# A change to a kernel

A Trainium2 kernel in raw Bass. Each change is traced through the code before it is run; then its result is given, and at the end why.

## The inputs

From the reference program:

~~~python
D_MODEL = 1024
BATCH = 1
SEQ = 256
DEPTH = 2
GRID_W = 64
N_MIXERS = 4
GROUP_WIDTH = D_MODEL // N_MIXERS
HEAD_DIM = 64
Q_BLOCK = 128
EPS = 1e-6
NA_HEADS = GROUP_WIDTH // HEAD_DIM
NA_WIN_ROWS = 8
NA_WIN_COLS = 16
DIFF_HEADS = GROUP_WIDTH // HEAD_DIM
DIFF_QK_DIM = HEAD_DIM // 2
DIFF_V_DIM = HEAD_DIM
GQA_HEADS = GROUP_WIDTH // HEAD_DIM
GQA_KV_HEADS = GQA_HEADS // 2
ROPE_THETA = 10000.0
MLA_HEADS = GROUP_WIDTH // HEAD_DIM
MLA_Q_LORA = GROUP_WIDTH
MLA_KV_LORA = GROUP_WIDTH // 2
MLA_NOPE_DIM = HEAD_DIM
MLA_ROPE_DIM = HEAD_DIM // 2
MLA_V_DIM = HEAD_DIM
D_FF = -(-8 * D_MODEL // (3 * 256)) * 256
IN_SIZES = (
    NA_HEADS * HEAD_DIM, NA_HEADS * HEAD_DIM, NA_HEADS * HEAD_DIM,
    DIFF_HEADS * 2 * DIFF_QK_DIM, DIFF_HEADS * 2 * DIFF_QK_DIM, DIFF_HEADS * DIFF_V_DIM,
    GQA_HEADS * HEAD_DIM, GQA_KV_HEADS * HEAD_DIM, GQA_KV_HEADS * HEAD_DIM,
    MLA_Q_LORA, MLA_KV_LORA, MLA_ROPE_DIM,
)
IN_WIDTH = sum(IN_SIZES)
DEPTH_2 = 4
def setup_inputs(seed=0):
    out = dict(first_inputs(seed))
    for name, value in second_inputs(seed + 1).items():
        if name != "x":
            out[name + "_2"] = value
    return out
def setup_inputs(seed=0):
    import zlib
    import numpy as np
    out = dict(_drawn_inputs(seed))
    spreads = {}
    factors = {'diff_lambda_q2': 3.355,
     'gqa_q_norm': 6.953,
     'gqa_k_norm': 6.639,
     'mla_q_norm': 5.989,
     'mla_kv_norm': 3.4,
     'nsa_q_norm_2': 8.0,
     'nsa_k_norm_2': 8.0,
     'conv_dw_b_2': 6.227,
     'conv_ln_g_2': 4.341,
     'conv_ln_b_2': 8.0,
     'moba_q_norm_2': 8.0,
     'moba_k_norm_2': 8.0}
    for name, (base, spread) in spreads.items():
        noise = np.random.default_rng([zlib.crc32(name.encode()), seed]).standard_normal(out[name].shape)
        drawn = base * np.exp(spread * noise) if base else spread * noise
        out[name] = __import__('jax').numpy.asarray(drawn.astype(out[name].dtype))
    for name, factor in factors.items():
        out[name] = (out[name] * factor).astype(out[name].dtype)
    return out
~~~

## The kernel

This version passes the check below. Parts that the changes do not touch are left out, as marked.

~~~python
import math
from contextlib import ExitStack
import numpy as np
import concourse.bass as bass
from concourse import mybir
F32 = mybir.dt.float32
F32R = mybir.dt.float32r
I32 = mybir.dt.int32
ALU = mybir.AluOpType
ACT = mybir.ActivationFunctionType
AX_X = mybir.AxisListType.X
P = 128
S, D = 256, 1024
TT = S // P
KT = D // P
# ... lines 16 to 19 left out
PK = 4
SLOTS = 4
GRID = 64
NA_H = DF_H = GQ_H = ML_H = 4
HD = 64
# ... lines 25 to 31 left out
CH_B = 512
NSA_IN = 2584
CMP_L, CMP_STRIDE, N_CMP, GROUPS = 32, 16, 15, 2
# ... lines 35 to 44 stand in the diff
QUAD = 32
LAGS = 8
PADDED = S + TAPS + 2
SHIFTED = S + 4 * (LAGS - 1)
LAYERS = [("A", 0), ("A", 1), ("nsa", 0), ("sb", 1), ("conv", 2), ("moba", 3)]
def rope_tables(pos, width):
# ... lines 51 to 57 left out
def constant_tables():
# ... lines 59 to 61 left out
    row, col = t // GRID, t % GRID
    both = {"ident": np.eye(P), "ones": np.ones((P, P))}
# ... lines 64 to 80 left out
        "before": tiles(np.where(t[:, None] < t[None, :], 0.0, NEG))[:, np.r_[0:S, S + P:2 * S]],
# ... lines 82 to 89 left out
    at, where = 0, {}
# ... lines 91 to 96 left out
        self.index, self.slot, self.parts = index, slot, parts
        self.floats = sum(kt * n for _, kt, n, _ in parts)
        self.before = -1
        self.landed = 0
# ... lines 101 to 108 left out
    def add(self, parts, ring=SLOTS):
        p = Piece(len(self.pieces), (len(self.pieces) - self.ring_start) % ring, parts)
        p.before = self.holder.get(p.slot, -1)
        self.slot_count[p.slot] = self.slot_count.get(p.slot, 0) + 16 * len(parts)
        p.landed = self.slot_count[p.slot]
# ... lines 114 to 121 left out
        self.chunks, self.out, self.gain, self.layer, self.post = chunks, out, gain, layer, post
        self.order = None
# ... lines 124 to 126 left out
        self.before = None
        self.row, self.l, self.uq, self.ukv, self.cmp = row, l, uq, ukv, cmp
        self.variant, self.first, self.n, self.per, self.ups, self.downs, self.kt = variant, first, n, per, ups, downs, kt
def add_gemm(plan, w, k_rows, width, out, order=None, between=None):
    chunks = []
    kt_all = k_rows // P
    for n0 in (range(0, width, W) if order is None else [W * c for c in order]):
        n = min(W, width - n0)
        pieces = []
        for k0 in range(0, kt_all, PK):
            kt = min(PK, kt_all - k0)
# ... lines 138 to 151 left out
def make_plan(A):
# ... lines 153 to 163 left out
    for index, (kind, l) in enumerate(LAYERS):
        if kind == "A":
            norm(8 * l, index, ("post_mix_norm", l))
            latent = []
            def up_projections():
                latent.append(plan.add([(0, 2, 384, ("rows", A["mla_w_uq"][l], 0, 0))]))
                latent.append(plan.add([(0, 1, 512, ("rows", A["mla_w_ukv"][l], 0, 0))]))
            g1 = add_gemm(plan, A["w_in"][l], D, A_IN, "proj", (4, 3, 2, 1, 0), {2: up_projections})
# ... lines 172 to 185 stand in the diff
            first = len(plan.pieces)
            n = FF_A // CH_A
            gu, down = A["ffn_w_gate_up"][l], A["ffn_w_down"][l]
# ... lines 189 to 200 left out
                                        "act_hi": n, "act_lo": n, "tile_done": 2, "y_sq": 2 * TT, "x_written": 2 * TT}))
        else:
            width = {"nsa": NSA_IN, "sb": 3 * D, "conv": 2 * D, "moba": 3 * D}[kind]
# ... lines 204 to 285 left out
        yield i, list(range(2, ph.n - 1))
    yield None, [ph.n - 1]
SEMS = ["x_landed", "const_landed", "second_landed", "vec_landed", "vec_later_landed", "row_landed", "na_landed", "post_landed",
# ... lines 289 to 295 stand in the diff
    plan, phases = make_plan(A)
    with ExitStack() as ctx:
        def sb(name, shape, dt=F32):
            return ctx.enter_context(nc.sbuf_tensor(name, shape, dt))
        def ps(name, shape):
            return ctx.enter_context(nc.psum_tensor(name, shape, F32))
        sem = {name: ctx.enter_context(nc.semaphore(name)) for name in SEMS}
# ... lines 303 to 309 left out
        hT_hi = sb("hT_hi", [P, KT, S], F32R)
        hT_lo = sb("hT_lo", [P, KT, S], F32R)
        proj = sb("proj", [P, TT, 3 * D])
        tiles = sb("tiles", [P, 20, S])
        prob = sb("prob", [P, 4, TT, S])
        probT = sb("probT", [P, 2, TT * S])
        aux_hi = sb("aux_hi", [P, PK * S], F32R)
        aux_lo = sb("aux_lo", [P, PK * S], F32R)
        both = sb("both", [P, where_both["ones"][1]])
# ... lines 319 to 331 left out
        subln = first_rows[:, 12 * HD:14 * HD].rearrange("p (l c) -> p l c", l=2)
        lam_rows = first_rows[:, 14 * HD:18 * HD].rearrange("p (l c) -> p l c", l=2)
        small = sb("small", [P, 224])
        norm_rstd = small[:, 184:186]
        newton = small[:, 152:184]
        ss = small[:, 2:34]
        rstd = small[:, 34:66]
        mx = small[:, 66:74]
        nmx = small[:, 74:82]
        den = small[:, 82:90]
        rec = small[:, 90:98]
        lam = small[:, 98:104]
# ... lines 344 to 349 stand in the diff
        def norm_bank(j):
            return (tr, up)[j // 2][:, j % 2, :]
        def sum_bank(ph, i, t):
            if ph.out in ("proj", "gated"):
                return acc[:, 2 * (i % 2) + t, :]
# ... lines 355 to 357 left out
        accT = acc[:, :, :].rearrange("p b (k s) -> p (b k) s", k=2)
# ... lines 359 to 367 left out
        ident = cb("ident")
# ... lines 369 to 388 left out
        def f32(ap):
            return ap.bitcast(F32)
        def col(name):
            return A_COLS[name]
        def bc(ap, shape):
            return ap.broadcast_to(shape)
# ... lines 395 to 399 left out
        for l in range(2):
            heads = gq_gain[:, l, :].rearrange("p (h c) -> p h c", c=HD)
# ... lines 402 to 417 left out
        def unit(q, k, outs, bias=None, scale=1.0, gate=None, pair=None, causal=False):
            return dict(q=q, k=k, outs=outs, bias=bias, scale=scale, gate=gate, pair=pair,
                        causal=causal)
        def score_columns(u, qt):
            return slice(P if u["causal"] and qt == 0 else S * qt, S * qt + S)
# ... lines 423 to 430 stand in the diff
        def half_rows(tile, row, rows):
            return tiles[row:row + rows, tile, :]
        def pair_steps():
            steps = []
            def pair(heads, bias=None, scale=1.0, diff=None):
                for qt in range(TT):
# ... lines 437 to 451 stand in the diff
                           HD * (t if u == 0 else 1 - t), 4 + u) for u in range(2)])
            for t in range(2):
# ... lines 454 to 459 stand in the diff
            return (up[:, :, 0:S], acc[:, 2:4, 0:S])[i % 2]
        NSA_ORDER = (0, 2, 4, 6, 1, 3, 5, 7)
        def c_share(hh):
            g = hh // 4
            return c_value[0:N_CMP, HD2 * g:HD2 * g + HD2], c_probT[:, hh // 4, hh % 4, :]
        def units_nsa():
            us = []
            for hh in NSA_ORDER:
                g = hh // 4
                for b in range(2):
# ... lines 470 to 472 left out
                    us.append(unit(tiles[:, hh, :], tiles[:, (10, 12)[b] + g, :], outs, bias=c2("causal"), causal=True,
                                   scale=float(HD2) ** -0.5, gate=gates[:, :, 8 * (b + 1) + hh], pair=(("open", "inner") if hh % 2 == 0 else ("open", "close"))[b]))
            return us
        def units_moba():
# ... lines 477 to 481 left out
            return [unit(tiles[:, hh, :], tiles[:, H2 + hh, :], outs(hh), bias=c2("causal"), causal=True,
                         scale=float(HD2) ** -0.5, pair="halves") for hh in range(H2)]
        x_tap = h[:, 0, 0:CMP_L * GROUPS * N_CMP]
# ... lines 485 to 546 left out
        def jobs_for(kind):
            def two(c, w=P, step=P):
                return [proj[:, t, c + step * i:c + step * i + w] for i in range(2) for t in range(TT)]
            if kind == "A":
                one = [proj[:, t, col("gq_k"):col("gq_k") + P] for t in range(TT)]
                ks = [[kcat[:, t, 2 * j + i, :] for i in range(2) for t in range(TT)] for j in range(2)]
                return [(two(col("df_q")), tiles[:, 4:6, :], 1.0), (two(col("df_k")), tiles[:, 6:8, :], 1.0),
                        (two(col("gq_q")), tiles[:, 8:10, :], -float(HD) ** -0.5), (one, tiles[:, 10:11, :], 1.0),
                        (two(2048, 96, 96), tiles[0:96, 11:13, :], -96.0 ** -0.5),
                        (two(2048 + 192, 96, 96), tiles[0:96, 13:15, :], -96.0 ** -0.5),
                        (ks[0], tiles[0:96, 15:17, :], 1.0), (ks[1], tiles[0:96, 17:19, :], 1.0),
                        (two(col("na_q")), tiles[:, 0:2, :], 1.0), (two(col("na_k")), tiles[:, 2:4, :], 1.0)]
            qs = [(two(2 * P * j), tiles[:, 2 * j:2 * j + 2, :], 1.0) for j in range(4)]
            if kind == "nsa":
                return qs + [(two(c), tiles[:, 8 + 2 * j:10 + 2 * j, :], 1.0)
                             for j, c in enumerate((1024, 1536, 2048, 1280))]
            if kind == "sb":
                qs = [(src, dst, float(HD2) ** -0.5) for src, dst, _ in qs]
            return qs + [(two(D + 2 * P * j), tiles[:, H2 + 2 * j:H2 + 2 * j + 2, :], 1.0) for j in range(4)]
# ... lines 566 to 587 left out
            sp.dma_start(both[:, :], A["both"]).then_inc(sem["const_landed"], 16)
# ... lines 589 to 649 left out
            def link(ins):
                done[0] += 1
                ins.then_inc(sem["pool_step"], 1)
                pool.wait_ge(sem["pool_step"], done[0])
# ... lines 654 to 718 left out
                pool.wait_ge(sem["pt_evac"], n["pt_evac"] + 2)
# ... lines 720 to 723 left out
                pool.wait_ge(sem["pt_evac"], n["pt_evac"] + 3)
# ... lines 725 to 757 left out
                            pool.wait_ge(sem["act_lo"], along(i, steps, lambda c: n["act_lo"] + 2 * c))
# ... lines 759 to 762 left out
                                .then_inc(sem["r2_ready"], 1)
                n.advance(ph)
        @block.scalar
        def _(act):
# ... lines 767 to 769 left out
            def link(ins):
                steps_done[0] += 1
                ins.then_inc(sem["act_step"], 1)
                act.wait_ge(sem["act_step"], steps_done[0])
# ... lines 774 to 788 left out
                        act.wait_ge(sem["hT_tr"], n["hT_tr"] + k // 2 + 1)
                    g = gain_col[:, ph.gain + k:ph.gain + k + 1]
                    nc.scalar.activation(hT_hi[:, k, :], norm_bank(k // 2)[:, S * (k % 2):S * (k % 2) + S], ACT.Copy,
                                         scale=g).then_inc(sem["hT_hi"], 1)
# ... lines 793 to 822 left out
                            act.wait_ge(sem["pt_ready"], n["pt_ready"] + 1)
# ... lines 824 to 826 left out
                            ins.then_inc(sem["pt_evac"], 1)
# ... lines 828 to 838 left out
                act.wait_ge(sem["pt_ready"], base + j + 1)
                nc.scalar.activation(padded_rows(j), pairs(tr[:, j % 2, :]), ACT.Copy).then_inc(sem["pt_evac"], 1)
# ... lines 841 to 865 left out
            def evac_job(j, dst, scale, base):
                act.wait_ge(sem["pt_ready"], base + j + 1)
                src = tr[0:dst.shape[0], j % 2, 0:dst.shape[1] * S].rearrange("p (a s) -> p a s", s=S)
                nc.scalar.activation(dst, src, ACT.Copy, scale=scale).then_inc(sem["pt_evac"], 1)
# ... lines 870 to 884 left out
                act.wait_ge(sem["pt_ready"], n["pt_ready"] + jj + 1)
# ... lines 886 to 890 left out
                act.wait_ge(sem["x_tap"], n["x_tap"] + 2 - b)
                nc.scalar.activation(aux_hi[:, 0:960], x_tap, ACT.Copy).then_inc(sem["aux_hi"], 1)
            def cmp_out(ph, b):
                act.wait_ge(sem["cmp_tr"], n["cmp_tr"] + 2 - b)
                nc.scalar.activation((c_keyT, c_valueT)[b], up[:, b, HD2:HD2 + 30], ACT.Copy)\
                    .then_inc(sem["cmp_evac"], 1)
            def cmp_raw(ph, b):
                act.wait_ge(sem["piece_used"], ph.cmp[b][1] + 1)
                nc.scalar.activation(c_raw[b], up[0:30, b, 0:HD2], ACT.Copy).then_inc(sem["cmp_raw"], 1)
# ... lines 900 to 940 left out
                    nc.scalar.activation(kcat[:, t, :, 0:HD], kv[:, :, 0:HD], ACT.Copy).then_inc(sem["kcat_a"], 1)
                act.wait_ge(sem["lam_ready"], n["lam_ready"] + 1)
                nc.scalar.activation(lam[:, 0:2], lam[:, 2:4], ACT.Exp).then_inc(sem["lam_exp"], 1)
# ... lines 944 to 956 left out
            def unit_pipeline(us, jobs, extra={}):
                with_T = [i for i, u in enumerate(us) if u["pair"] != 0]
                for i in range(len(us) + 3):
                    if i < len(us):
# ... lines 961 to 963 left out
                        for qt in range(TT):
# ... lines 965 to 967 left out
                            nc.scalar.activation(dst, src, ACT.Exp, bias=nmx[:, c:c + 1],
                                                 scale=u["scale"], accum_out=den[:, c:c + 1]).then_inc(sem["p_exp"], 1)
                    if i >= 2 and (i - 2) in with_T:
                        j = with_T.index(i - 2)
                        act.wait_ge(sem["pt_ready"], n["pt_ready"] + jobs + j + 1)
                        if j >= 2:
                            act.wait_ge(sem["o_done"], n["o_done"] + j - 1)
                        width = S + P if us[i - 2]["causal"] else TT * S
                        nc.scalar.activation(probT[:, j % 2, 0:width], tr[:, (jobs + j) % 2, 0:width], ACT.Copy)\
                            .then_inc(sem["pt_evac"], 1)
                    if i in extra:
                        extra[i]()
            def mix_out_hi(ks, n_o):
                act.wait_ge(sem["o_done"], n["o_done"] + n_o)
                for k in ks:
                    nc.scalar.activation(hT_hi[:, k, :], accT[:, k, :], ACT.Copy).then_inc(sem["hT_hi"], 1)
            def pair_exp(step, i):
                slot = i % 4
                act.wait_ge(sem["s_max"], n["s_max"] + i + 1)
                for u in range(2):
# ... lines 988 to 1029 stand in the diff
                nc.scalar.activation(gates, proj[:, :, 2560:2584], ACT.Sigmoid).then_inc(sem["gate_ready"], 1)
                cmp_out(ph, 0)
                act.wait_ge(sem["pt_ready"], n["pt_ready"] + 7)
                nc.scalar.activation(c_value[0:N_CMP, :], tr[0:N_CMP, 0, 0:2 * HD2], ACT.Copy)\
                    .then_inc(sem["pt_evac"], 1)
                nsa_job(7, 5)
                nsa_job(8, 6)
                def c_exp():
                    act.wait_ge(sem["c_sub"], n["c_sub"] + 1)
                    nc.scalar.activation(c_score, c_score, ACT.Exp, scale=float(HD2) ** -0.5).then_inc(sem["c_exp"], 1)
# ... lines 1040 to 1096 left out
                        nc.scalar.activation(hT_hi[:, k - 1, :], silu[:, k - 1, :], ACT.Copy).then_inc(sem["hT_hi"], 1)
# ... lines 1098 to 1126 left out
                        act.wait_ge(sem["g_ready"], along(i, steps, lambda c: n["g_ready"] + c + 1))
# ... lines 1128 to 1135 left out
                        act.wait_ge(sem["r2_ready"], along(i, steps, lambda c: n["r2_ready"] + jobs * c + j + 1))
                        src = (ffn_product if ph.variant == "A" else ffn_r2)[:, W * j:W * j + W]
                        nc.scalar.activation((last_hi if final else aux_hi)[:, W * j:W * j + W], src, ACT.Copy)\
                            .then_inc(sem["act_hi"], 1)
# ... lines 1140 to 1164 left out
        def _(dve):
# ... lines 1166 to 1168 left out
            def link(ins):
                done[0] += 1
                ins.then_inc(sem["dve_step"], 1)
                dve.wait_ge(sem["dve_step"], done[0])
            def mark(ins):
                done[0] += 1
                ins.then_inc(sem["dve_step"], 1)
# ... lines 1176 to 1202 left out
                    dve.wait_ge(sem["hT_hi"], n["hT_hi"] + 2 * (k // 2) + 2)
# ... lines 1204 to 1206 left out
                        in1=f32(hT_hi[:, k, :]), op0=ALU.mult, op1=ALU.subtract).then_inc(sem["hT_lo"], 1)
# ... lines 1208 to 1287 left out
                        nc.vector.tensor_scalar(nmx[:, c], mx[:, c], -u["scale"], None, ALU.mult)\
# ... lines 1289 to 1292 left out
                        dve.wait_ge(sem["p_exp"], n["p_exp"] + 2 * i)
# ... lines 1294 to 1305 left out
                                                               op0=ALU.mult, op1=ALU.add).then_inc(sem["p_norm"], 1)
                            else:
                                nc.vector.tensor_scalar(pq, pq, r, None, ALU.mult).then_inc(sem["p_norm"], 1)
# ... lines 1309 to 1312 left out
                    dve.wait_ge(sem["hT_hi"], n["hT_hi"] + 2 * (k // 2) + 2)
                    nc.vector.tensor_tensor(hT_lo[:, k, :], accT[:, k, :], f32(hT_hi[:, k, :]), ALU.subtract)\
                        .then_inc(sem["hT_lo"], 1)
# ... lines 1316 to 1318 left out
            def A_0(ph):
# ... lines 1320 to 1328 left out
                ins.then_inc(sem["prep"], 1)
            def A_1(ph):
# ... lines 1331 to 1334 left out
                root(rstd[:, 0:12], ss[:, 0:12], HD).then_inc(sem["gq_root"], 1)
                for k in range(3):
                    dve.wait_ge(sem["aux_hi"], n["aux_hi"] + (2 if k < 2 else 3))
                    g = 96 + 2 * ph.l + k if k < 2 else 100 + ph.l
                    nc.vector.scalar_tensor_tensor(
                        out=aux_lo[:, S * k:S * k + S], in0=tr[:, k // 2, S * (k % 2):S * (k % 2) + S],
                        scalar=gain_col[:, g:g + 1], in1=f32(aux_hi[:, S * k:S * k + S]), op0=ALU.mult,
                        op1=ALU.subtract).then_inc(sem["aux_lo"], 1)
            def A_2(ph):
# ... lines 1344 to 1347 left out
                nc.vector.tensor_copy(proj[:, 1, A_IN:A_IN + W], tr[:, 1, :]).then_inc(sem["lat_d"], 1)
            def A_3(ph):
# ... lines 1350 to 1352 left out
                nc.vector.tensor_reduce(lam[:, 2:4], pr, AX_X, ALU.add).then_inc(sem["lam_ready"], 1)
# ... lines 1354 to 1360 left out
            def steps_early(l):
                dve.wait_ge(sem["lam_exp"], n["lam_exp"] + 1)
                link(nc.vector.tensor_tensor(lam[:, 5:6], lam[:, 1:2], lam[:, 0:1], ALU.subtract))
                link(nc.vector.tensor_scalar(lam[:, 4:5], lam[:, 5:6], -(0.8 - 0.6 * math.exp(-0.3 * l)), None, ALU.add))
                dve.wait_ge(sem["na_ready"], n["na_ready"] + NA_H)
# ... lines 1366 to 1373 stand in the diff
                if step["bias"] is None:
                    nc.vector.tensor_reduce(nmx[:, 2 * slot:2 * slot + 2], pair_banks(i), AX_X, ALU.min)\
                        .then_inc(sem["s_max"], 1)
                else:
                    for u in range(2):
                        ins = nc.vector.tensor_tensor_reduce(
# ... lines 1380 to 1439 stand in the diff
                    dve.wait_ge(sem["heads_sq"], n["heads_sq"] + TT * s + t + 1)
                    sq = head_sq[t][:, 0:heads * HD2].rearrange("p (h c) -> p h c", c=HD2)
                    link(nc.vector.tensor_reduce(ss[:, cols[t]:cols[t] + heads], sq, AX_X, ALU.add))
                a, b = cols[0], cols[1] + heads
                root(rstd[:, a:b], ss[:, a:b], HD2).then_inc(sem["heads_root"], 1)
            def heads_rope(kind, s, t):
                views, heads, cols, gain = head_set(kind, s)
# ... lines 1447 to 1461 left out
                for a in (0, 64):
                    ins = nc.vector.tensor_tensor(part(tmp, a), part(v, 64 - a), table(128 + a, 192 + a), ALU.mult)
# ... lines 1464 to 1466 left out
            def cmp_taps(b):
                t0 = (8, 14)[b]
                dve.wait_ge(sem["pt_evac"], n["pt_evac"] + 2 - b)
# ... lines 1470 to 1474 left out
                nc.vector.tensor_tensor(dst, src, pos, ALU.add).then_inc(sem["x_tap"], 1)
            def cmp_lo(b):
                dve.wait_ge(sem["x_tap"], n["x_tap"] + 2 - b)
# ... lines 1478 to 1510 left out
                dve.wait_ge(sem["c_ready"], n["c_ready"] + 1)
# ... lines 1512 to 1517 left out
                    .then_inc(sem["c_sub"], 1)
                dve.wait_ge(sem["gate_ready"], n["gate_ready"] + 1)
# ... lines 1520 to 1537 left out
                    nc.vector.tensor_tensor(sb_logit[i], up[:, i % 2, 0:SEEN], c2("before"), ALU.add)\
# ... lines 1539 to 1555 left out
                dve.wait_ge(sem["pt_evac"], n["pt_evac"] + 4)
# ... lines 1557 to 1583 left out
                    dve.wait_ge(sem["hT_hi"], n["hT_hi"] + k + 1)
                    nc.vector.tensor_tensor(hT_lo[:, k, :], silu[:, k, :], f32(hT_hi[:, k, :]), ALU.subtract)\
                        .then_inc(sem["hT_lo"], 1)
# ... lines 1587 to 1612 left out
                            dve.wait_ge(sem["rows_done"], n["rows_done"] + 1)
                            nc.vector.tensor_copy(rstd_rows, rows_bank).then_inc(sem["rows_taken"], 1)
                            dve.wait_ge(sem["rows_taken"], n["rows_taken"] + 1)
                        dve.wait_ge(sem["piece_used"], along(i, steps, used))
                        if steps[0] > 0:
                            dve.wait_ge(sem["r2_ready"], along(i, steps, lambda c: n["r2_ready"] + c))
                            dve.wait_ge(sem["act_lo"], along(i, steps, lambda c: n["act_lo"] + c))
# ... lines 1620 to 1622 left out
                            .then_inc(sem["g_ready"], 1)
                        nc.vector.tensor_tensor(pairs(up_scaled), sums[1], factors, ALU.mult)\
                            .then_inc(sem["u_ready"], 1)
                        if steps[0] > 0:
                            next_piece(0)
                        dve.wait_ge(sem["u_ready"], along(i, steps, lambda c: n["u_ready"] + c + 1))
                        dve.wait_ge(sem["r_ready"], along(i, steps, lambda c: n["r_ready"] + c + 1))
                        nc.vector.tensor_tensor(ffn_product, gate_silu, up_scaled, ALU.mult).then_inc(sem["r2_ready"], 1)
# ... lines 1631 to 1633 left out
                        dve.wait_ge(sem["act_hi"], along(i, steps, lambda c: n["act_hi"] + jobs * c + j + 1))
# ... lines 1635 to 1667 left out
        def _(pe):
# ... lines 1669 to 1775 left out
            def job(j, src, base):
                if j >= 2:
                    pe.wait_ge(sem["pt_evac"], base + j - 1)
                for b, ap in enumerate(src):
                    last = nc.tensor.transpose(tr[0:ap.shape[1], j % 2, P * b:P * b + P], ap, ident)
                last.then_inc(sem["pt_ready"], 1)
# ... lines 1782 to 1853 left out
            def unit_pipeline(us, jobs, extra={}):
                with_T = [i for i, u in enumerate(us) if u["pair"] != 0]
                for i in range(len(us) + 3):
# ... lines 1857 to 1867 left out
                    if i >= 2 and (i - 2) in with_T:
                        j = with_T.index(i - 2)
                        pe.wait_ge(sem["p_norm"], n["p_norm"] + 2 * (j + 1))
                        if jobs + j >= 2:
                            pe.wait_ge(sem["pt_evac"], n["pt_evac"] + jobs + j - 1)
# ... lines 1873 to 1882 left out
                        last.then_inc(sem["pt_ready"], 1)
                    if i >= 3 and (i - 3) in with_T:
                        j = with_T.index(i - 3)
                        u = us[i - 3]
                        pe.wait_ge(sem["pt_evac"], n["pt_evac"] + jobs + j + 1)
# ... lines 1888 to 1903 left out
                        last.then_inc(sem["o_done"], 1)
                    if i in extra:
                        extra[i]()
            def mix_A(ph):
                def late_jobs():
                    pe.wait_ge(sem["evac_a"], n["evac_a"])
                    pe.wait_ge(sem["evac_d"], n["evac_d"])
# ... lines 1911 to 1922 stand in the diff
                    if i < len(steps):
                        step = steps[i]
                        if steps[i - 2]["bias"] is not None:
                            pe.wait_ge(sem["s_max"], n["s_max"] + i - 1)
# ... lines 1927 to 1966 stand in the diff
                for jj in range(2, 6):
                    job(jj, jobs[jj - 2][0], n["pt_evac"])
                cmp_turn(0)
                pe.wait_ge(sem["cmp_evac"], n["cmp_evac"] + 2)
                pe.wait_ge(sem["pt_evac"], n["pt_evac"] + 5)
# ... lines 1972 to 1974 left out
                last.then_inc(sem["pt_ready"], 1)
                pe.wait_ge(sem["evac_a"], n["evac_a"])
                pe.wait_ge(sem["evac_d"], n["evac_d"])
                pe.wait_ge(sem["pt_evac"], n["pt_evac"] + 6)
# ... lines 1979 to 1984 left out
                last.then_inc(sem["c_ready"], 1)
# ... lines 1986 to 1988 left out
                pe.wait_ge(sem["pt_evac"], n["pt_evac"] + 9)
# ... lines 1990 to 2155 left out
def kernel(**inputs):
# ... lines 2157 to 2163 left out
    for name, a in given.items():
        arrays["in_" + name] = a
        A[name] = nc.dram_tensor("in_" + name, list(a.shape), mybir.dt.from_np(a.dtype), kind="ExternalInput").ap()
# ... lines 2167 to 2171 left out
~~~

## The check

Each version is built for the chip and then run in the instruction-level simulator with its race detector on. The run must end, and the outputs must be finite and agree with the reference within bounds. A version can fail by a data race, a semaphore race, a deadlock, NaN or inf, wrong values, a read of memory that it has not written, or a refusal by the build. The simulator fills memory that was never written with NaN and refuses most reads of bytes that still belong to an earlier tile.

## Change 1, to the kernel above

~~~diff
--- before.py
+++ after.py
@@ -35,10 +35,9 @@
 TAPS = 31
 CONV_PE = 6
 PAIR_STEPS = 20
-STEP_ORDER = (4, 12, 5, 13, 6, 7, 14, 8, 9, 15, 10, 11, 0, 1, 2, 3, 16, 17, 18, 19)
+STEP_ORDER = (4, 5, 6, 7, 8, 9, 10, 11, 12, 13, 14, 15, 0, 1, 2, 3, 16, 17, 18, 19)
 TURN_LAG = 3
-NA_LAST, DF_LAST, GQ_LAST = (max(STEP_ORDER.index(i) for i in range(a, b)) for a, b in ((0, 4), (4, 12), (12, 16)))
-NA_FIRST, ML_FIRST = (min(STEP_ORDER.index(i) for i in range(a, a + 4)) for a in (0, 16))
+DIFF_TURN = 13
 STEPS_EARLY = 2
 JOBS_EARLY, JOBS_A = 8, 10
 EARLY = 4
@@ -172,14 +171,15 @@
             phases.append(g1)
             uq, ukv = latent
             c = mix_counts(units(PAIR_STEPS, PAIR_STEPS, 10))
+            c.update({"pt_evac": 10 + PAIR_STEPS // 2, "pt_evac_d": PAIR_STEPS // 2, "p_norm": 0, "o_taken": 5, "diff_sq": 1})
             c.update({"prep": 1, "lat_sq": 4, "gq_root": 1, "gq_prep": 1, "ml_prep": 1, "lat_a": 2, "lat_d": 2,
                       "na_flip": 1, "na_ready": NA_H, "aux_tr": 2, "aux_hi": 3, "aux_lo": 3,
-                      "lam_ready": 1, "lam_exp": 1, "hT_tr": 1, "kcat_a": 2, "od_ready": 1, "od_taken": 2})
+                      "lam_ready": 1, "lam_exp": 1, "hT_tr": 4, "kcat_a": 2, "od_ready": 1})
             phases.append(Phase("mixA", l=l, uq=uq, ukv=ukv, counts=c))
             g1.mix = phases[-1]
             g2 = add_gemm(plan, A["w_o"][l], D, D, "y")
             g2.row = 2 * l
-            g2.order = (4, 5, 2, 3, 0, 1, 6, 7)
+            g2.order = (2, 3, 4, 5, 0, 1, 6, 7)
             phases.append(g2)
             norm(16 + 8 * l, None, ("post_ffn_norm", l))
             plan.align()
@@ -289,7 +289,7 @@
         "out_stored", "hi_ready", "lo_ready", "piece_used", "x_written", "ss_ready", "rstd_ready", "tile_done", "y_sq", "hT_tr", "hT_hi",
         "hT_lo", "evac_a", "evac_d", "s_ready", "s_max", "p_exp", "p_norm", "pt_ready", "pt_evac", "o_done",
         "prep", "lat_sq", "gq_root", "gq_prep", "ml_prep", "lat_a", "lat_d", "tab_ready", "heads_sq", "heads_root", "heads_scaled", "aux_tr", "aux_hi", "aux_lo", "na_ready", "na_flip", "lam_ready", "lam_exp", "kcat_a", "r_ready",
-        "r2_ready", "g_ready", "u_ready", "rows_done", "rows_taken", "act_hi", "act_lo", "od_ready", "od_taken", "cmp_raw", "cmp_tr", "cmp_evac", "x_tap", "gate_ready", "c_ready", "c_sub",
+        "r2_ready", "g_ready", "u_ready", "rows_done", "rows_taken", "act_hi", "act_lo", "od_ready", "od_taken", "o_taken", "diff_sq", "pt_evac_d", "cmp_raw", "cmp_tr", "cmp_evac", "x_tap", "gate_ready", "c_ready", "c_sub",
         "c_exp", "c_prob", "c_turned", "c_turn_evac", "sb_z", "sb_n", "sb_exp", "sb_log", "sb_sp", "sb_sum", "sb_diff", "sb_prob", "pad_ready", "tap_tr", "tap_evac", "quads_ready", "rows_out", "conv_used", "diag_ready", "conv_evac", "conv_done", "mean_ready", "centred", "sq_ready",
         "var_ready", "normed", "silu_ready", "dve_step", "act_step", "pool_step", "vec_tr", "vec_evac"]
 def first_second_block(nc, A, out, conv_rows, where_both, where_first, where_second):
@@ -344,6 +344,8 @@
         gates = small[:, 104:152].rearrange("p (t b) -> p t b", t=TT)
         c_max = small[:, 186:202]
         c_rec = small[:, 202:218]
+        pair_den = small[:, 186:202]
+        pair_rec = small[:, 202:218]
         acc = ps("acc", [P, 4, W])
         tr = ps("tr", [P, 2, W])
         up = ps("up", [P, 2, W])
@@ -423,8 +425,19 @@
         def scores_of(slot):
             return prob[:, slot, :, :].rearrange("p t s -> p (t s)")
         def turn_index(j):
-            return JOBS_EARLY + j if j < STEPS_EARLY else JOBS_A + j
-        O_PLACE = {0: 0, 1: 1, 2: 2, 3: 3, 4: 0, 5: 1, 6: 2, 7: 3}
+            if j < STEPS_EARLY:
+                return JOBS_EARLY + j
+            return JOBS_A + j + (j >= DIFF_TURN)
+        def by_vector(j):
+            return j % 2 == 1
+        def evacs(index):
+            by_a, by_d = min(index + 1, JOBS_EARLY), 0
+            if index >= JOBS_EARLY + STEPS_EARLY:
+                by_a += min(index - JOBS_EARLY - STEPS_EARLY + 1, JOBS_A - JOBS_EARLY)
+            for j in range(PAIR_STEPS):
+                if turn_index(j) <= index:
+                    by_a, by_d = by_a + (not by_vector(j)), by_d + by_vector(j)
+            return by_a, by_d
         def causal_outs(dst, v_col):
             v = [proj[:, kt, v_col:v_col + HD2] for kt in range(TT)]
             return [(dst, v[0], ("columns", 0, S)), (dst[:, P:S], v[1], ("columns", S, S + P))]
@@ -437,15 +450,15 @@
                     steps.append(dict(qt=qt, heads=heads, bias=bias and [b[:, S * qt:S * qt + S] for b in bias],
                                       scale=scale, diff=diff))
             def head(q, k, v_col, row, k_tile):
-                return dict(q=q, k=k, v=[proj[:, kt, v_col:v_col + HD] for kt in range(TT)],
-                            out=accT[row:row + HD, O_PLACE[k_tile], :])
+                return dict(q=q, k=k, v=[proj[:, kt, v_col:v_col + HD] for kt in range(TT)], place=2 * (k_tile % 2) + row // HD)
             for t in range(2):
                 pair([head(half_rows(t, HD * u, HD), half_rows(2 + t, HD * u, HD), col("na_v") + HD * (2 * t + u), HD * u, t)
                       for u in range(2)], bias=[na_bias[:, 2 * t + u, :] for u in range(2)], scale=float(HD) ** -0.5)
             for hh in range(DF_H):
                 t, row = hh // 2, 64 * (hh % 2)
                 pair([dict(q=half_rows(4 + t, row + 32 * m, 32), k=half_rows(6 + t, row + 32 * m, 32),
-                           v=[proj[:, kt, col("df_v") + HD * hh:col("df_v") + HD * hh + HD] for kt in range(TT)])
+                           v=[proj[:, kt, col("df_v") + HD * hh:col("df_v") + HD * hh + HD] for kt in range(TT)],
+                           place=2 * m + hh % 2)
                       for m in range(2)], bias=[c1("dist")] * 2, scale=df_slope(hh), diff=hh)
             for t in range(2):
                 pair([head(half_rows(8 + t, HD * u, HD), half_rows(10, HD * u, HD), col("gq_v") + HD * u,
@@ -454,6 +467,18 @@
                 pair([head(tiles[0:96, 11 + 2 * t + u, :], tiles[0:96, 15 + 2 * t + u, :],
                            A_IN + 128 * (2 * t + u) + 64, HD * u, 6 + t) for u in range(2)])
             return [steps[i] for i in STEP_ORDER]
+        def den_at(i, u):
+            step = pair_steps()[i]
+            at = 8 * (i // 4 % 2) + 4 * step["qt"] + step["heads"][u]["place"]
+            return pair_den[:, at:at + 1]
+        def group_bank(g):
+            return acc[:, g % 2, :].rearrange("p (t a c) -> p t a c", t=TT, c=HD)
+        def group_cols(g):
+            at = 256 * (1, 1, 2, 0, 3)[g]
+            return h[:, :, at:at + 256]
+        def group_tiles(g):
+            at = 2 * (1, 1, 2, 0, 3)[g]
+            return slice(at, at + 2)
         def pair_bank(i, u):
             return (up[:, u, 0:S], acc[:, 2 + u, 0:S])[i % 2]
         def pair_banks(i):
@@ -988,42 +1013,37 @@
                     c, dst = 2 * slot + u, prob[:, slot, u, :]
                     src = dst if step["bias"] is not None else pair_bank(i, u)
                     nc.scalar.activation(dst, src, ACT.Exp, bias=nmx[:, c:c + 1], scale=-1.0,
-                                         accum_out=den[:, c:c + 1]).then_inc(sem["p_exp"], 1)
+                                         accum_out=den_at(i, u)).then_inc(sem["p_exp"], 1)
             def mix_A(ph):
-                def pair_out_hi(ks):
-                    for k in ks:
-                        nc.scalar.activation(hT_hi[:, k, :], accT[:, O_PLACE[k], :], ACT.Copy).then_inc(sem["hT_hi"], 1)
+                def out_hi(g, bank, turned):
+                    act.wait_ge(sem["hT_tr"], n["hT_tr"] + turned)
+                    nc.scalar.activation(hT_hi[:, group_tiles(g), :], bank.rearrange("p (k s) -> p k s", k=2), ACT.Copy)\
+                        .then_inc(sem["hT_hi"], 2)
                 steps = pair_steps()
                 for i in range(STEPS_EARLY, len(steps) + TURN_LAG + 1):
                     if i < len(steps):
                         pair_exp(steps[i], i)
-                    if 0 <= i - TURN_LAG < len(steps):
-                        j = i - TURN_LAG
-                        width = S if steps[j]["diff"] is not None else 2 * S
-                        act.wait_ge(sem["pt_ready"], n["pt_ready"] + turn_index(j) + 1)
+                    j = i - TURN_LAG
+                    if 0 <= j < len(steps) and not by_vector(j):
+                        act.wait_ge(sem["pt_ready"], n["pt_ready"] + turn_index(j) + 1 - (j >= DIFF_TURN))
                         if j >= 2:
                             act.wait_ge(sem["o_done"], n["o_done"] + j - 1)
-                        nc.scalar.activation(probT[:, j % 2, 0:width], tr[:, j % 2, 0:width], ACT.Copy)\
+                        nc.scalar.activation(probT[:, j % 2, :], tr[:, turn_index(j) % 2, :], ACT.Copy)\
                             .then_inc(sem["pt_evac"], 1)
                     if i == STEPS_EARLY + TURN_LAG - 1:
-                        for j in range(JOBS_EARLY, JOBS_A):
-                            _, dst, scale = jobs_for("A")[j]
-                            evac_job(j + STEPS_EARLY, dst, scale, n["pt_ready"])
-                    if i == GQ_LAST + 5:
-                        act.wait_ge(sem["o_done"], n["o_done"] + GQ_LAST + 1)
-                        pair_out_hi((4, 5))
-                    if i == DF_LAST + 5:
-                        act.wait_ge(sem["o_done"], n["o_done"] + DF_LAST + 1)
-                        nc.scalar.activation(h[:, 0, 0:512], acc[:, 1, :], ACT.Copy).then_inc(sem["od_taken"], 1)
-                        nc.scalar.activation(h[:, 0, 512:1024], acc[:, 1, :], ACT.Square).then_inc(sem["od_taken"], 1)
-                    if i == DF_LAST + 8:
-                        act.wait_ge(sem["hT_tr"], n["hT_tr"] + 1)
-                        pair_out_hi((2, 3))
-                    if i == NA_LAST + 6:
-                        act.wait_ge(sem["o_done"], n["o_done"] + NA_LAST + 1)
-                        pair_out_hi((0, 1))
-                act.wait_ge(sem["o_done"], n["o_done"] + PAIR_STEPS)
-                pair_out_hi((6, 7))
+                        for k in range(JOBS_EARLY, JOBS_A):
+                            _, dst, scale = jobs_for("A")[k]
+                            evac_job(k + STEPS_EARLY, dst, scale, n["pt_ready"])
+                    if i == 12:
+                        act.wait_ge(sem["o_taken"], n["o_taken"] + 2)
+                        nc.scalar.activation(group_cols(4), group_cols(1), ACT.Square).then_inc(sem["diff_sq"], 1)
+                    if i == 15:
+                        out_hi(1, tr[:, (turn_index(DIFF_TURN) - 1) % 2, :], 1)
+                    if i == 17:
+                        out_hi(2, acc[:, 0, :], 2)
+                    if i == 21:
+                        out_hi(3, acc[:, 1, :], 3)
+                out_hi(4, acc[:, 0, :], 4)
             def mix_nsa(ph):
                 for jj in range(2, 6):
                     nsa_job(jj, jj - 2)
@@ -1366,8 +1386,6 @@
                 steps = pair_steps()
                 for i in range(STEPS_EARLY):
                     pair_max(steps[i], i)
-                    if i:
-                        pair_scaled(steps[i - 1], i - 1)
             def pair_max(step, i):
                 slot = i % 4
                 dve.wait_ge(sem["s_ready"], n["s_ready"] + i + 1)
@@ -1380,60 +1398,72 @@
                             prob[:, slot, u, :], pair_bank(i, u), step["bias"][u], -step["scale"], -LOWEST, ALU.add,
                             ALU.min, nmx[:, 2 * slot + u:2 * slot + u + 1])
                     ins.then_inc(sem["s_max"], 1)
-            def pair_scaled(step, i):
-                slot = i % 4
-                c = slice(2 * slot, 2 * slot + 2)
-                dve.wait_ge(sem["p_exp"], n["p_exp"] + 2 * (i + 1))
-                link(nc.vector.reciprocal(rec[:, c], den[:, c]))
-                p0, p1 = prob[:, slot, 0, :], prob[:, slot, 1, :]
-                r0, r1 = (rec[:, 2 * slot + u:2 * slot + u + 1] for u in range(2))
-                if step["diff"] is not None:
-                    mark(nc.vector.tensor_scalar(r1, r1, lam[:, 4:5], None, ALU.mult))
-                    link(nc.vector.tensor_scalar(p0, p0, r0, None, ALU.mult))
-                    nc.vector.scalar_tensor_tensor(out=p1, in0=p1, scalar=r1, in1=p0, op0=ALU.mult, op1=ALU.add)\
-                        .then_inc(sem["p_norm"], 2)
-                else:
-                    nc.vector.tensor_scalar(p0, p0, r0, None, ALU.mult).then_inc(sem["p_norm"], 1)
-                    nc.vector.tensor_scalar(p1, p1, r1, None, ALU.mult).then_inc(sem["p_norm"], 1)
             def mix_A(ph):
                 l = ph.l
-                od = h[:, 0, 0:512].rearrange("p (a c) -> p a c", c=HD)
-                def diff_sums():
-                    dve.wait_ge(sem["od_taken"], n["od_taken"] + 2)
-                    sq = h[:, 0, 512:1024].rearrange("p (a c) -> p a c", c=HD)
-                    link(nc.vector.tensor_reduce(ss[:, 16:24], sq, AX_X, ALU.add))
+                steps = pair_steps()
+                def group_rec(g):
+                    dve.wait_ge(sem["p_exp"], n["p_exp"] + 8 * (g + 1))
+                    rec = pair_rec[:, 8 * (g % 2):8 * (g % 2) + 8]
+                    link(nc.vector.reciprocal(rec, pair_den[:, 8 * (g % 2):8 * (g % 2) + 8]))
+                    if g < 2:
+                        r1 = rec.rearrange("p (t a) -> p t a", t=TT)[:, :, 2:4]
+                        link(nc.vector.tensor_scalar(r1, r1, lam[:, 4:5], None, ALU.mult))
+                def group_out(g):
+                    dve.wait_ge(sem["o_done"], n["o_done"] + 4 * (g + 1))
+                    rec = pair_rec[:, 8 * (g % 2):8 * (g % 2) + 8].rearrange("p (t a) -> p t a", t=TT)
+                    rec = bc(rec.unsqueeze(3), [P, TT, 4, HD])
+                    dst = group_cols(4 if g < 2 else g)
+                    ins = nc.vector.tensor_tensor(dst.rearrange("p t (a c) -> p t a c", c=HD), group_bank(g), rec, ALU.mult)
+                    if g < 2:
+                        link(ins)
+                        ins = nc.vector.tensor_tensor(group_cols(1)[:, :, 128 * g:128 * g + 128], dst[:, :, 0:128],
+                                                      dst[:, :, 128:256], ALU.add)
+                    ins.then_inc(sem["o_taken"], 1)
                 def diff_root():
+                    dve.wait_ge(sem["diff_sq"], n["diff_sq"] + 1)
+                    sums = ss[:, 16:24].rearrange("p (t a) -> p t a", t=TT)
+                    link(nc.vector.tensor_reduce(sums, group_cols(4).rearrange("p t (a c) -> p t a c", c=HD), AX_X, ALU.add))
                     link(root(rstd[:, 16:24], ss[:, 16:24], HD))
                 def diff_gain():
-                    link(nc.vector.tensor_tensor(od, od, bc(rstd[:, 16:24].unsqueeze(2), [P, 8, HD]), ALU.mult))
+                    od = group_cols(1).rearrange("p t (a c) -> p t a c", c=HD)
+                    r = rstd[:, 16:24].rearrange("p (t a) -> p t a", t=TT)
+                    link(nc.vector.tensor_tensor(od, od, bc(r.unsqueeze(3), [P, TT, 4, HD]), ALU.mult))
                     keep = 1.0 - (0.8 - 0.6 * math.exp(-0.3 * l))
-                    nc.vector.scalar_tensor_tensor(out=od, in0=od, scalar=keep,
-                                                   in1=bc(subln[:, l, :].unsqueeze(1), [P, 8, HD]), op0=ALU.mult,
-                                                   op1=ALU.mult).then_inc(sem["od_ready"], 1)
-                def pair_out_lo(ks, landed):
+                    gain = bc(subln[:, l, :].unsqueeze(1), [P, 4, HD])
+                    for t in range(TT):
+                        ins = nc.vector.scalar_tensor_tensor(out=od[:, t, :, :], in0=od[:, t, :, :], scalar=keep, in1=gain,
+                                                             op0=ALU.mult, op1=ALU.mult)
+                    ins.then_inc(sem["od_ready"], 1)
+                def out_lo(g, bank, landed):
                     dve.wait_ge(sem["hT_hi"], n["hT_hi"] + landed)
-                    for k in ks:
-                        nc.vector.tensor_tensor(hT_lo[:, k, :], accT[:, O_PLACE[k], :], f32(hT_hi[:, k, :]), ALU.subtract)\
-                            .then_inc(sem["hT_lo"], 1)
-                steps = pair_steps()
+                    k = group_tiles(g)
+                    nc.vector.tensor_tensor(hT_lo[:, k, :], bank.rearrange("p (k s) -> p k s", k=2), f32(hT_hi[:, k, :]),
+                                            ALU.subtract).then_inc(sem["hT_lo"], 2)
                 for i in range(STEPS_EARLY, len(steps) + TURN_LAG + 1):
                     if i < len(steps):
                         pair_max(steps[i], i)
-                    if i <= len(steps):
-                        pair_scaled(steps[i - 1], i - 1)
-                    if i == GQ_LAST + 6:
-                        pair_out_lo((4, 5), 2)
-                    if i == DF_LAST + 5:
-                        diff_sums()
-                    if i == DF_LAST + 6:
+                    j = i - TURN_LAG
+                    if 0 <= j < len(steps) and by_vector(j):
+                        dve.wait_ge(sem["pt_ready"], n["pt_ready"] + turn_index(j) + 1 - (j >= DIFF_TURN))
+                        if j >= 2:
+                            dve.wait_ge(sem["o_done"], n["o_done"] + j - 1)
+                        nc.vector.tensor_copy(probT[:, j % 2, :], tr[:, turn_index(j) % 2, :]).then_inc(sem["pt_evac_d"], 1)
+                    if i in (4, 8, 12, 16, 20):
+                        group_rec(i // 4 - 1)
+                    if i in (8, 12, 16, 20):
+                        group_out(i // 4 - 2)
+                    if i == 13:
                         diff_root()
-                    if i == DF_LAST + 7:
+                    if i == 14:
                         diff_gain()
-                    if i == DF_LAST + 8:
-                        pair_out_lo((2, 3), 4)
-                    if i == NA_LAST + 7:
-                        pair_out_lo((0, 1), 6)
-                pair_out_lo((6, 7), 8)
+                    if i == 16:
+                        out_lo(1, tr[:, (turn_index(DIFF_TURN) - 1) % 2, :], 2)
+                    if i == 18:
+                        out_lo(2, acc[:, 0, :], 4)
+                    if i == 22:
+                        out_lo(3, acc[:, 1, :], 6)
+                group_out(4)
+                out_lo(4, acc[:, 0, :], 8)
             def heads_root(kind, s):
                 views, heads, cols, _ = head_set(kind, s)
                 for t in range(TT):
@@ -1911,12 +1941,18 @@
                     for j in range(JOBS_EARLY, JOBS_A):
                         keep_clock(acc[:, 0, 0:S], 3)
                         job(j + STEPS_EARLY, jobs_for("A")[j][0], n["pt_evac"])
-                def diff_turn():
-                    pe.wait_ge(sem["od_ready"], n["od_ready"] + 1)
+                def turn_free(index):
+                    by_a, by_d = evacs(index - 2)
+                    pe.wait_ge(sem["pt_evac"], n["pt_evac"] + by_a)
+                    if by_d:
+                        pe.wait_ge(sem["pt_evac_d"], n["pt_evac_d"] + by_d)
+                    if index == turn_index(DIFF_TURN) + 1:
+                        pe.wait_ge(sem["hT_lo"], n["hT_lo"] + 2)
+                def out_turn(g, bank):
+                    at = group_cols(g)
                     for k in range(2):
                         for t in range(TT):
-                            last = nc.tensor.transpose(accT[:, O_PLACE[2 + k], P * t:P * t + P],
-                                                       h[:, 0, 256 * t + P * k:256 * t + P * k + P], ident)
+                            last = nc.tensor.transpose(bank[:, S * k + P * t:S * k + P * t + P], at[:, t, P * k:P * k + P], ident)
                     last.then_inc(sem["hT_tr"], 1)
                 steps = pair_steps()
                 for i in range(STEPS_EARLY, len(steps) + TURN_LAG + 1):
@@ -1927,40 +1963,50 @@
                         else:
                             pe.wait_ge(sem["p_exp"], n["p_exp"] + 2 * (i - 1))
                         pair_scores(step, i)
-                    if 0 <= i - TURN_LAG < len(steps):
-                        j = i - TURN_LAG
-                        pe.wait_ge(sem["pt_evac"], n["pt_evac"] + turn_index(j) - 1)
-                        both_heads = steps[j]["diff"] is None
-                        for u in ((0, 1) if both_heads else (1,)):
-                            pe.wait_ge(sem["p_norm"], n["p_norm"] + 2 * j + u + 1)
+                    j = i - TURN_LAG
+                    if 0 <= j < len(steps):
+                        turn_free(turn_index(j))
+                        for u in range(2):
+                            pe.wait_ge(sem["p_exp"], n["p_exp"] + 2 * j + u + 1)
                             for kt in range(TT):
-                                at = P * (TT * u + kt) if both_heads else P * kt
-                                last = nc.tensor.transpose(tr[:, j % 2, at:at + P],
+                                at = P * (TT * u + kt)
+                                last = nc.tensor.transpose(tr[:, turn_index(j) % 2, at:at + P],
                                                            prob[:, j % 4, u, P * kt:P * kt + P], ident)
                         last.then_inc(sem["pt_ready"], 1)
                     if i == STEPS_EARLY + TURN_LAG - 1:
                         late_jobs()
-                    if i == DF_LAST + 8:
-                        diff_turn()
+                    if i == 15:
+                        turn_free(turn_index(DIFF_TURN) - 1)
+                        pe.wait_ge(sem["od_ready"], n["od_ready"] + 1)
+                        out_turn(1, tr[:, (turn_index(DIFF_TURN) - 1) % 2, :])
+                    if i == 17:
+                        pe.wait_ge(sem["o_taken"], n["o_taken"] + 3)
+                        out_turn(2, acc[:, 0, :])
+                    if i == 21:
+                        pe.wait_ge(sem["o_taken"], n["o_taken"] + 4)
+                        out_turn(3, acc[:, 1, :])
                     if i > TURN_LAG:
                         j = i - TURN_LAG - 1
                         step = steps[j]
-                        pe.wait_ge(sem["pt_evac"], n["pt_evac"] + turn_index(j) + 1)
-                        if j == NA_FIRST:
-                            pe.wait_ge(sem["hT_lo"], n["hT_lo"] + 2)
-                        if j == ML_FIRST:
+                        by_a, by_d = evacs(turn_index(j))
+                        if by_vector(j):
+                            pe.wait_ge(sem["pt_evac_d"], n["pt_evac_d"] + by_d)
+                        else:
+                            pe.wait_ge(sem["pt_evac"], n["pt_evac"] + by_a)
+                        if j in (8, 12):
+                            pe.wait_ge(sem["o_taken"], n["o_taken"] + j // 4 - 1)
+                        if j == 16:
                             pe.wait_ge(sem["hT_lo"], n["hT_lo"] + 4)
-                        for kt in range(TT):
-                            if step["diff"] is not None:
-                                at = 256 * step["qt"] + HD * step["diff"]
-                                last = nc.tensor.matmul(acc[:, 1, at:at + HD], probT[:, j % 2, P * kt:P * kt + P],
-                                                        step["heads"][0]["v"][kt], start=kt == 0, stop=kt == TT - 1)
-                                continue
-                            for u in range(2):
-                                head, at = step["heads"][u], P * (TT * u + kt)
-                                last = nc.tensor.matmul(head["out"][:, P * step["qt"]:P * step["qt"] + P], head["v"][kt],
-                                                        probT[:, j % 2, at:at + P], start=kt == 0, stop=kt == TT - 1)
+                        for u in range(2):
+                            head = step["heads"][u]
+                            at = 256 * step["qt"] + HD * head["place"]
+                            for kt in range(TT):
+                                last = nc.tensor.matmul(acc[:, j // 4 % 2, at:at + HD],
+                                                        probT[:, j % 2, P * (TT * u + kt):P * (TT * u + kt) + P],
+                                                        head["v"][kt], start=kt == 0, stop=kt == TT - 1)
                         last.then_inc(sem["o_done"], 1)
+                pe.wait_ge(sem["o_taken"], n["o_taken"] + 5)
+                out_turn(4, acc[:, 0, :])
             def mix_nsa(ph):
                 jobs = jobs_for("nsa")
                 pe.wait_ge(sem["prep"], n["prep"] + 4)
~~~

### Trace

1. The hunks, in order.
 - `STEP_ORDER` becomes diff steps 4 to 11, then GQA, NA, MLA; `DIFF_TURN = 13`.
 - Counts: `pt_evac` 20, new `pt_evac_d` 10, `o_taken` 5, `diff_sq` 1, `hT_tr` 4; `g2.order` altered.
 - `SEMS` gains `o_taken`, `diff_sq`, `pt_evac_d`.
 - `pair_den` and `pair_rec` are views of `small[:, 186:218]`.
 - `turn_index` skips an index from 13 on; `by_vector`, `evacs` are new.
 - Heads carry `place`; `den_at`, `group_bank` (acc banks 0 and 1), `group_cols` (h) and `group_tiles` are new.
 - ACT: even turns only, `out_hi`, Square into h.
 - DVE: `pair_scaled` is gone; odd turns copied out of `tr`; `group_rec`, `group_out`, `out_lo`.
 - PE: `turn_free`, `out_turn`, turns gated on `p_exp`, PV written as [query, head] into acc bank `j // 4 % 2`. `late_jobs` stays as it was.

2. Counts. `pt_evac`: ten jobs plus even j gives 20. `pt_evac_d`: j = 1, 3, ..., 19 gives 10. `o_taken`: five groups. `hT_tr`: out_turn 1 to 4. `hT_hi` and `hT_lo` rise by 2 four times, 8 each. These agree.

3. `pair_den` reuse. Steps 0 to 3 fill half 0, steps 4 to 7 half 1, steps 8 to 11 half 0 again. Can exp(8) overwrite half 0 before its reciprocal? ACT's exp(8) waits `s_max` 9, from DVE trip 8; `group_rec(0)` ran on DVE in trip 4 and ends in `link`, which waits for completion. Closed. For `pair_rec`, `group_rec(2)` in trip 12 rewrites half 0, which `group_out(0)` read in trip 8 and closed with `link(ins)`.

4. `prob` slots. Exp(i) rewrites slot i%4, which the turn of j = i-4 read on PE in trip i-1. Scores i are issued after it, and the Trainium skill's TensorE page states that matmuls complete in program order, so `s_ready` i+1 covers the read.

5. PV banks. Group 2 (j = 8) reuses bank 0 after `o_taken` 1, group 3 (j = 12) bank 1 after `o_taken` 2. Group 4 (j = 16) needs bank 0 after the outputs of group 2 were turned into it: it waits `hT_lo` 4, which `out_lo(2)` reaches in DVE trip 18. PE j = 16 comes in trip 20, so the wait can be met.

6. Index 23 belongs to `out_turn(1)`. `turn_index(12)` = 22, slot 0; index 23, slot 1; `turn_index(13)` = 24, slot 0; `turn_index(14)` = 25, slot 1. `turn_free(23)` uses `evacs(21)`, covering j = 11 on DVE. `turn_free(25)` adds `hT_lo` 2, set by `out_lo(1)` in DVE trip 16, which needs ACT trip 15 and PE trip 15. No cycle. `pt_ready` subtracts one for j >= 13 because index 23 signals `hT_tr`; correct.

7. Other possible cycles. DVE trip 12 waits `o_done` 8 (PE trip 11); ACT trip 12 waits `o_taken` 2; DVE trip 13 waits `diff_sq`; PE trip 15 waits `od_ready` (DVE trip 14). Each trip depends on the same or an earlier one, in an order each queue can follow.

8. The early turns on `tr`, by hand. Indices 0 to 7 are early jobs, 8 is j = 0, 9 is j = 1, 10 and 11 are the late jobs, 12 is j = 2. ACT's increments of `pt_evac`: eight for jobs 0 to 7, the ninth for j = 0 in trip 3. In trip 4, j = 1 has `by_vector(1)` true, so ACT skips it and goes to `evac_job(10)`, the tenth, then `evac_job(11)`, the eleventh. The copy of j = 1 out of `tr[:, 1, :]` is now on DVE, signalling only `pt_evac_d`.

9. Does the job writing index 11 wait for that copy? `late_jobs` calls `job(j + STEPS_EARLY, ..., n["pt_evac"])`, so `job(10)` and `job(11)`. The helper has one wait, `pe.wait_ge(sem["pt_evac"], base + j - 1)`: 9 for job 10 and 10 for job 11. Nine means j = 0 is out of slot 0, right for job 10. Ten used to mean that index 9 had been evacuated. Now the tenth increment is ACT's `evac_job(10)`, a read of slot 0. Job 11 then transposes into `tr[.., 1, ..]`, the very bank that DVE's `tensor_copy(probT[:, 1, :], tr[:, 1, :])` reads.

10. Is there an indirect order? PE's tenth `pt_evac` comes from ACT after pair_exp(4), which waited `s_max` 5. That increment belongs to `pair_max(4)` on DVE, which stands before the j = 1 copy in the same trip 4, so it does not include the copy. `late_jobs` also waits `evac_a` and `evac_d` at their counts from before the mix: nothing there. In `late_jobs`, `keep_clock` is called only with acc bank 0; its body is left out, but a wait on `pt_evac_d` is not among its arguments. PE's first printed wait that covers the copy, `pt_evac_d` 1, comes later: `turn_free(12)` uses `evacs(10)`, giving by_d = 1, in trip 5, and the PV of j = 1 also follows in trip 5. Both are after job 11. So PE's write of slot 1 and DVE's read of it are unordered.

11. Which kind of fault is it? The waits themselves can be met by only one engine's increments, since ACT alone raises `pt_evac`, so the semaphore counting is clean. It is an unordered write and read of one PSUM bank by two engines. The Trainium skill's PSUM page says that such accesses to one bank and quadrant must be guarded by a semaphore, and that an overlap is a collision with wrong reads. Timing may let the copy finish first, since ACT must do two exps and an evacuation, but that is no order.

12. New operands otherwise: DVE reads one PSUM operand at a time (`group_bank` with SBUF `rec`, `bank` with SBUF `hT_hi`), which is allowed. `group_cols(4)` is rewritten by Square only after `o_taken` 2, and by `group_out(4)` after `diff_root` has read it on the same engine.

13. Forecast: the remaining traced accesses close by printed waits. The `tr` slot 1 reuse between DVE's j = 1 copy and PE's job 11 does not, because `job` still counts only `pt_evac`. The race detector should report this as a data race in the first mixA phase. No deadlock precedes it.

Verdict before the run: it fails with a data race (chance of passing: 6 in 100).

### Result

The version failed with a data race.

~~~text
PsumBankConflict: PSUM bank conflict (core 0): PE WRITE(tr) and the earlier DVE READ(tr) both use PSUM bank 5, partitions 0-31, and nothing orders them: the earlier instruction is DVE instruction #105 and engine PE is only synchronized with DVE instructions through #104.
Prior Instruction I-3265 : DVE TensorCopy wait:S[pt_ready]>=10 out=[dt.float32@probT_set+512:[[1024, 128], [1, 512]]] in=[dt.float32@tr_set+512:[[1024, 128], [1, 512]]]  update:S[pt_evac_d]++1
Current Instruction I-6152 :  PE Matmult wait:S[pt_evac]>=10 out=[dt.float32@tr_set+512:[[1024, 128], [1, 128]]] in=[dt.float32@both_set:[[256, 128], [1, 128]], dt.float32@proj_set+256:[[6144, 128], [1, 128]]] start_tensor_calc=True stop_tensor_calc=True is_transpose=True tile_size=(128, 128) tile_position=(0, 0) 
Prior Instruction Traceback:
  File 
~~~

## Trying a fix

Step 9 found it. The earlier DVE read, `pt_ready` >= 10 with `pt_evac_d` as update, is the j = 1 copy; the PE write after `pt_evac` >= 10 is `job(11)`. `late_jobs` needs `turn_free` for each index, so DVE's evacuation counts too.

~~~diff
--- before.py
+++ after.py
@@ -1941,4 +1941,5 @@
                     for j in range(JOBS_EARLY, JOBS_A):
                         keep_clock(acc[:, 0, 0:S], 3)
+                        turn_free(j + STEPS_EARLY)
                         job(j + STEPS_EARLY, jobs_for("A")[j][0], n["pt_evac"])
                 def turn_free(index):
~~~

`turn_free(11)` takes `evacs(9)` = (9, 1), so job 11 waits for the j = 1 copy. That copy needs only `s_ready` 5 and `pt_ready` 10, both signalled by PE before `late_jobs`, so no cycle forms. No count changes. The other printed `tr` reuses already use `evacs`. The risk is a second fault in left-out users of `h` or of the accumulator banks after the mix, which the first race hid. Chance of passing: 80 in 100.

The patched version passed the check.

The pass bears out the cause; the patched version was not run on a chip. `turn_free(11)` supplies the missing order and cures the fault, giving up only an overlap of job 11 with DVE's copy that was never safe. Only index 11 needs it, not each index as the try has it: `turn_free(10)` waits for `pt_evac` 9 alone, as `job(10)` already does, and the `pt_evac` 9 in `turn_free(11)` adds nothing to the 10 that `job(11)` waits for. The lines in which `pair_scores` signals `s_ready` are left out; that the run ended bears out that no cycle forms. "The other printed `tr` reuses already use `evacs`" holds within `mix_A`; outside it the printed waits of `unit_pipeline` for a free `tr` bank are on `pt_evac` alone, where ACT makes the copies.

## Why change 1 failed

Two engines that use one PSUM bank and quadrant need an order between them: the Trainium skill's PSUM page. Before the change ACT copied every turn and both late jobs out of `tr` in index order, so one `pt_evac` count named the bank that was free.

On a chip (not run) that page says overlap raises `PSUM_COLLISION` and corrupts the read; whether they overlap depends on timing.

The trace in hindsight. The forecast was right, and by the right cause. Steps 9 and 10 decided it and hold: the first found the wait that now counts another bank's copy, the second excluded the indirect order.

Step 8 took the eight early evacuations as ACT's from `evacs`, since the lines that run them are left out; step 10 left open the body of `keep_clock`. The message settles that neither orders the copy before job 11.

To carry over. When part of the copies out of a reused buffer moves to another engine with its own semaphore, recount every wait on the old semaphore, including those in unchanged helpers, and check which slot's copy its value now stands for.
